# A change to a kernel

A Trainium2 kernel in raw Bass. Each change is traced through the code before it is run; then its result is given, and at the end why.

## The inputs

From the reference program:

~~~python
D_MODEL = 1024
BATCH = 1
SEQ = 512
DEPTH = 4
CHUNK = 64
N_MIXERS = 3
CONV_A_WIDTH = 31
CONV_C_WIDTH = 3
SGU_BLOCK = 128
SGU_HEADS = 8
SGU_WIDTH = 2 * D_MODEL
SGU_GROUP = SGU_WIDTH // SGU_HEADS
D_FF = -(-8 * D_MODEL // (3 * 256)) * 256
D_PLE = 256
ALPHA = (2 * DEPTH) ** 0.25
BETA = (8 * DEPTH) ** -0.25
LN_EPS = 1e-5
N_A = (DEPTH + 2) // 3
N_B = (DEPTH + 1) // 3
N_C = DEPTH // 3
kernel_name = "interleaved_conv_sgu_shortconv_deepnorm_trunk"
_drawn_inputs = setup_inputs
def setup_inputs(seed: int = 0) -> dict:
    key = jax.random.key(seed)
    ks = jax.random.split(key, 32)
    f32 = jnp.float32
    def nrm(k, shape, scale):
        return jax.random.normal(k, shape, f32) * scale
    D, E = D_MODEL, SGU_WIDTH
    return {
        "x": nrm(ks[0], (BATCH, SEQ, D), 1.0),
        "p": nrm(ks[1], (DEPTH, BATCH, SEQ, D_PLE), 1.0),
        "a_w_pw1": nrm(ks[2], (N_A, D, 2 * D), D ** -0.5),
        "a_b_pw1": nrm(ks[3], (N_A, 2 * D), 0.02),
        "a_w_dw": nrm(ks[4], (N_A, CONV_A_WIDTH, D), CONV_A_WIDTH ** -0.5),
        "a_b_dw": nrm(ks[5], (N_A, D), 0.02),
        "a_ln_g": 1.0 + nrm(ks[6], (N_A, D), 0.02),
        "a_ln_b": nrm(ks[7], (N_A, D), 0.02),
        "a_w_pw2": nrm(ks[8], (N_A, D, D), BETA * D ** -0.5),
        "b_w_in": nrm(ks[9], (N_B, D, 2 * E), D ** -0.5),
        "b_b_in": nrm(ks[10], (N_B, 2 * E), 0.02),
        "b_ln_g": 1.0 + nrm(ks[11], (N_B, E), 0.02),
        "b_ln_b": nrm(ks[12], (N_B, E), 0.02),
        "b_w_s": nrm(ks[13], (N_B, SGU_HEADS, SGU_BLOCK, SGU_BLOCK), SGU_BLOCK ** -0.5),
        "b_b_s": 1.0 + nrm(ks[14], (N_B, SGU_HEADS, SGU_BLOCK), 0.02),
        "b_w_out": nrm(ks[15], (N_B, E, D), BETA * E ** -0.5),
        "c_w_in": nrm(ks[16], (N_C, D, 3 * D), D ** -0.5),
        "c_w_conv": nrm(ks[17], (N_C, CONV_C_WIDTH, D), CONV_C_WIDTH ** -0.5),
        "c_w_out": nrm(ks[18], (N_C, D, D), BETA * D ** -0.5),
        "ln1_g": 1.0 + nrm(ks[19], (DEPTH, D), 0.02),
        "ln1_b": nrm(ks[20], (DEPTH, D), 0.02),
        "ln2_g": 1.0 + nrm(ks[21], (DEPTH, D), 0.02),
        "ln2_b": nrm(ks[22], (DEPTH, D), 0.02),
        "ffn_w_gate": nrm(ks[23], (DEPTH, D, D_FF), D ** -0.5),
        "ffn_w_up": nrm(ks[24], (DEPTH, D, D_FF), D ** -0.5),
        "ffn_w_down": nrm(ks[25], (DEPTH, D_FF, D), BETA * D_FF ** -0.5),
        "ple_w_gate": nrm(ks[26], (DEPTH, D, D), D ** -0.5),
        "ple_w_proj": nrm(ks[27], (DEPTH, D_PLE, D), D_PLE ** -0.5),
        "ple_norm_g": 1.0 + nrm(ks[28], (DEPTH, D), 0.02),
    }
def setup_inputs(seed=0):
    import zlib
    import numpy as np
    out = dict(_drawn_inputs(seed))
    spreads = {}
    factors = {'a_b_pw1': 8.0,
     'a_b_dw': 8.0,
     'a_ln_g': 54.896,
     'a_ln_b': 55.532,
     'b_b_in': 8.0,
     'b_ln_g': 64.0,
     'b_ln_b': 64.0,
     'b_b_s': 64.0,
     'ple_norm_g': 3.228,
     'ln1_g': 3.374,
     'ln1_b': 3.429,
     'ln2_g': 3.327,
     'ln2_b': 3.459}
    for name, (base, spread) in spreads.items():
        noise = np.random.default_rng([zlib.crc32(name.encode()), seed]).standard_normal(out[name].shape)
        drawn = base * np.exp(spread * noise) if base else spread * noise
        out[name] = __import__('jax').numpy.asarray(drawn.astype(out[name].dtype))
    for name, factor in factors.items():
        out[name] = (out[name] * factor).astype(out[name].dtype)
    return out
~~~

## The kernel

This version passes the check below. Parts that the changes do not touch are left out, as marked.

~~~python
from contextlib import ExitStack
import concourse.bass as bass
from concourse import mybir
ALU = mybir.AluOpType
ACT = mybir.ActivationFunctionType
F32 = mybir.dt.float32
F32R = mybir.dt.float32r
P = 128
BANK = 512
D_MODEL = 1024
SEQ = 512
DEPTH = 4
CHUNK = 64
TAPS_A = 31
TAPS_C = 3
TAPS_PE = 16
SGU_BLOCK = 128
SGU_HEADS = 8
SGU_WIDTH = 2 * D_MODEL
D_FF = 2816
D_PLE = 256
ALPHA = (2 * DEPTH) ** 0.25
EPS = 1e-5
DT = D_MODEL // P
FT = D_FF // P
ET = SGU_WIDTH // P
TT = SEQ // P
PAD = TAPS_A - 1
UK = 2
RING = 4
TILES = 4
LEAD = RING
class Group:
    def __init__(self, stage, index, g, unit, units, mark):
        self.stage, self.index, self.g, self.unit, self.units, self.mark = stage, index, g, unit, units, mark
# ... lines 36 to 39 left out
    def end(self):
        return self.mark + self.units - 1 + TILES
class Stage:
    def __init__(self, kind, layer, k_tiles):
        self.kind, self.layer, self.k_tiles = kind, layer, k_tiles
        self.groups = []
        self.src0 = self.gate0 = self.prod0 = self.norm = self.out0 = self.stats_g = None
# ... lines 47 to 58 stand in the diff
            at["unit"] += grp.units
            at["mark"] = grp.end()
            if gated or kind == "ple_gate":
                at["gate"] += 1 if gated else 2
            if gated or kind == "short_gate":
                at["prod"] += 1
            freed[grp.g] = {
                "conv_in": ("prod_ready", at["prod"]), "short_in": ("prod_ready", at["prod"]),
                "ffn_in": ("prod_ready", at["prod"]), "short_gate": ("prod_ready", at["prod"]),
                "ple_gate": ("gate_ready", at["gate"]), "ple_proj": ("proj_freed", 2 * layer + i + 1),
                "sgu_u": ("gelu_u", i + 1), "sgu_v": ("vsum_ready", i + 1),
                "mixer_out": (("ysum_ready", at["norm"] + 1), ("z_ready", 5 * at["norm"] + 5))[i % 2],
                "ffn_out": (("ysum_ready", at["norm"] + 1), ("z_ready", 5 * at["norm"] + 5))[i % 2],
            }[kind]
        stages.append(s)
        return s
    def norm(s):
        s.norm, s.stats_g = at["norm"], at["g"]
# ... lines 77 to 80 left out
    def write(s, tiles=DT):
        s.out0 = at["x"]
        at["x"] += tiles
    for layer in range(DEPTH):
        width = DT
        if layer % 3 == 0:
            s = stage("conv_in", layer, DT, 4)
            s.taps_g = at["g"]
            freed[at["g"]] = ("taps_added", TILES * (layer // 3 + 1))
# ... lines 90 to 101 stand in the diff
            width = ET
            write(s, ET)
# ... lines 104 to 122 left out
def trunk(nc, ins, out):
    stages, totals, freed = plan()
# ... lines 125 to 128 left out
    with ctx:
# ... lines 130 to 140 left out
        a_hi, a_at = sb("a_hi", DT * SEQ, F32R)
        a_lo, _ = sb("a_lo", DT * SEQ, F32R)
        a_f32 = also("a_f32", 2 * DT * SEQ, F32, a_at)
        h_hi, h_at = sb("h_hi", FT * SEQ, F32R)
        h_lo, _ = sb("h_lo", FT * SEQ, F32R)
        h_f32 = also("h_f32", 2 * FT * SEQ, F32, h_at)
        tmp, _ = sb("tmp", 6 * SEQ)
        mean, _ = sb("mean", SEQ)
# ... lines 149 to 152 left out
        ident, _ = sb("ident", P)
        ones, _ = sb("ones", P)
# ... lines 155 to 157 left out
        psum = ctx.enter_context(nc.psum_tensor("psum", [P, 8 * BANK], F32))
# ... lines 159 to 161 left out
        def tiles(t, m, n=1, width=SEQ):
            return t[:, m * width:(m + n) * width]
        def tile3(t, m, n, width=SEQ):
            return tiles(t, m, n, width).rearrange("p (n s) -> p n s", n=n)
        def many(ap, n):
            return ap.rearrange("p (o w) -> p o w", o=1).broadcast_to([P, n, ap.shape[1]])
        def bank(g, j, n=1):
            b = (g % 2) * TILES + j
            return psum[:, b * BANK:(b + n) * BANK]
        def banks3(g, j, n):
            return bank(g, j, n).rearrange("p (n s) -> p n s", n=n)
        def col(name, vec, m=0):
            c = ROW0[name] + vec * DT + m
            return prm[:, c:c + 1]
        HL = FT
# ... lines 177 to 179 left out
        CONV_Y = HL + 8
        PROJ = 8
        PROJ_SQ = HL + 8
        V_BIAS, ROW_SUM, B_S, W_T, W_S = HL + 10, HL + 14, HL + 16, HL + 18, HL + 20
# ... lines 184 to 190 left out
        def following(s):
            return stages[stages.index(s) + 1]
        def ffn_in(layer):
            return next(s for s in stages if s.kind == "ffn_in" and s.layer == layer)
        def sem(name):
            return ctx.enter_context(nc.semaphore(name))
# ... lines 197 to 199 left out
        pe_done = sem("pe_done")
        x_hi_ready = sem("x_hi_ready")
        x_ready = sem("x_ready")
# ... lines 203 to 206 left out
        ysum_ready = sem("ysum_ready")
        centre_done = sem("centre_done")
# ... lines 209 to 214 stand in the diff
        var_ready = sem("var_ready")
        std_ready = sem("std_ready")
# ... lines 217 to 219 left out
        taps_done = sem("taps_done")
        taps_added = sem("taps_added")
# ... lines 222 to 232 left out
        gelu_u = sem("gelu_u")
        vsum_ready = sem("vsum_ready")
# ... lines 235 to 238 left out
        ws_t_done = sem("ws_t_done")
        ws_t_ready = sem("ws_t_ready")
        rowsum_done = sem("rowsum_done")
        rowsum_saved = sem("rowsum_saved")
        mix_done = sem("mix_done")
        uf_ready = sem("uf_ready")
        sgu_landed = sem("sgu_landed")
# ... lines 246 to 264 left out
            def add(self, ins_):
                ins_.then_inc(self.s, 1)
                self.n += 1
            def settle(self, back=0):
                if self.n > back:
                    self.eng.wait_ge(self.s, self.n - back)
# ... lines 271 to 294 left out
        def _(sp):
# ... lines 296 to 322 left out
            for s in stages:
# ... lines 324 to 345 left out
                for grp in s.groups:
                    for ku in range(grp.units):
                        u = grp.unit + ku
                        if s.kind == "ffn_out" and grp.index == 0 and ku == 9:
                            sp.wait_ge(pe_done, s.groups[0].mark)
                            sp.dma_start(p_raw.rearrange("p (t d) -> p t d", t=TT),
                                         ins["p"][s.layer, 0].rearrange("(t p) d -> p t d", p=P))\
# ... lines 353 to 359 stand in the diff
                            sp.dma_start(tiles(h_f32, B_S, 2), ins["b_b_s"].rearrange("a h t -> a (h t)")
                                         .broadcast_to([P, SGU_HEADS * SGU_BLOCK])).then_inc(sgu_landed, 16)
                            sp.dma_start(tiles(h_f32, W_S, 2).rearrange("p (h s) -> p h s", h=SGU_HEADS),
                                         ins["b_w_s"][0].rearrange("h t s -> t h s")).then_inc(sgu_landed, 16)
# ... lines 364 to 382 left out
        def _(pe):
# ... lines 384 to 399 left out
            def take_half(g):
                if g >= 2:
                    name, count = freed[g - 2]
                    pe.wait_ge(by_name[name], count)
                elif g == 1:
                    pe.wait_ge(prm_ready, 2)
# ... lines 406 to 410 left out
            def unit_by_k(s, grp, ku, waits):
                slot, by_token = (grp.unit + ku) % RING, s.kind == "sgu_v"
                for a in range(UK):
                    k = ku * UK + a
                    hi, lo = source(s, k)
                    if waits:
                        pe.wait_ge(x_hi_ready, s.src0 + k + 1)
                        for j in range(TILES):
                            st_hi, st_lo, mv_hi, mv_lo = operands(slot, a, j, hi, lo, by_token)
                            pe.matmul(bank(grp.g, j), st_lo, mv_hi, start=(k == 0), stop=False)
                            pe.matmul(bank(grp.g, j), st_hi, mv_hi, start=False, stop=False)
                        pe.wait_ge(x_ready, s.src0 + k + 1)
                        for j in range(TILES):
                            st_hi, st_lo, mv_hi, mv_lo = operands(slot, a, j, hi, lo, by_token)
                            done = pe.matmul(bank(grp.g, j), st_hi, mv_lo, start=False, stop=False)
                        continue
                    for j in range(TILES):
                        st_hi, st_lo, mv_hi, mv_lo = operands(slot, a, j, hi, lo, by_token)
                        pe.matmul(bank(grp.g, j), st_lo, mv_hi, start=(k == 0), stop=False)
                        pe.matmul(bank(grp.g, j), st_hi, mv_lo, start=False, stop=False)
                        done = pe.matmul(bank(grp.g, j), st_hi, mv_hi, start=False, stop=False)
                done.then_inc(pe_done, 1)
            def unit_by_tile(s, grp, ku, waits):
                slot, by_token = (grp.unit + ku) % RING, s.kind == "sgu_v"
                if waits:
                    pe.wait_ge(x_ready, s.src0 + (ku + 1) * UK)
                for j in range(TILES):
                    for a in range(UK):
                        k = ku * UK + a
                        st_hi, st_lo, mv_hi, mv_lo = operands(slot, a, j, *source(s, k), by_token)
# ... lines 441 to 444 left out
            def source(s, k):
# ... lines 446 to 453 left out
                return tiles(a_hi, k), tiles(a_lo, k)
            def centre(s):
# ... lines 456 to 479 stand in the diff
                else:
                    pe.wait_ge(pt_ready, 2 * s.layer + k)
                o = bank(s.stats_g, 3)
                for t in range(TT):
                    last = pe.transpose(o[:, t * P:(t + 1) * P], p_raw[:, t * D_PLE + k * P:t * D_PLE + (k + 1) * P],
                                        ident[:, :])
                last.then_inc(pt_done, 1)
            def group(s, grp, u0):
                for ku in range(grp.units):
                    pe.wait_ge(lo_ready, u0 + (ku + 1))
                    if s.kind == "ffn_out" and grp.index == 0:
                        pe.wait_ge(hidden_ready, len(ffn_in(s.layer).groups) * s.layer + ku + 1)
                    if s.kind == "ple_proj" and grp.index == 0:
                        pe.wait_ge(pt_ready, 2 * (s.layer + 1))
                    waits = grp.index == 0 and s.kind not in ("ffn_out", "ple_proj")
                    (unit_by_tile if ku == grp.units - 1 else unit_by_k)(s, grp, ku, waits)
                    if grp.index == 1 and s.kind in ("mixer_out", "ffn_out"):
                        if ku == 1:
# ... lines 498 to 505 stand in the diff
                        pe.wait_ge(rms_sums, s.layer + 1)
                        take_half(grp.g + 1)
                        pe.matmul(bank(grp.g + 1, 0), ones[:, :], tiles(h_f32, PROJ_SQ), start=True, stop=True)\
                            .then_inc(rms_done, 1)
            for s in stages:
                for grp in s.groups[:1] if s.kind == "ffn_in" else s.groups:
                    if s.kind == "ple_gate" and grp.index == 1:
                        pe.wait_ge(rms_var, s.layer + 1)
# ... lines 514 to 526 stand in the diff
                        for grp in s.groups[1:3]:
                            pe.wait_ge(prod_ready, it * 2 + (s.prod0 + grp.index - 1))
                            group(s, grp, it * per + grp.unit)
                if s.kind == "conv_in":
                    take_half(s.taps_g)
                    for i in range(TILES):
                        pe.wait_ge(prod_ready, s.prod0 + 3 + i // 2)
                        pe.wait_ge(diag_ready, TILES * (s.layer // 3) + i + 1)
                        for k in range(TAPS_PE):
# ... lines 536 to 555 stand in the diff
                        if f % TILES == 0:
                            take_half(g)
                        head = f * P // (SGU_WIDTH // SGU_HEADS)
                        for t in range(TT):
                            last = pe.matmul(bank(g, f % TILES)[:, t * P:(t + 1) * P],
# ... lines 561 to 573 left out
        def _(act):
# ... lines 575 to 586 left out
            def split_to(end):
                for u in range(split_end[0], min(end, totals["unit"])):
                    split(u % RING, 32 * (u // RING + 1), used[u - RING] if u >= RING else None)
                split_end[0] = max(end, split_end[0])
# ... lines 591 to 601 left out
            def norm_first(s, z):
                n = s.norm
                act.wait_ge(centre_done, n + 1)
                act.activation(mean[:, :], bank(s.stats_g, 0), ACT.Copy, scale=2.0).then_inc(centre_saved, 1)
                if s.kind == "ffn_out":
                    embed(s, 0)
                act.wait_ge(z_ready, 5 * n + 1)
                act.activation(tiles(tmp, 0, 4), z(0, 4), ACT.Square).then_inc(sq_ready, 1)
            def embed(s, k):
                act.wait_ge(pt_done, 2 * s.layer + k + 1)
# ... lines 612 to 625 stand in the diff
                act.activation(var[:, :], var[:, :], ACT.Sqrt).then_inc(std_ready, 1)
            def norm_finish(s, z, func, gain, bias, vec, out_hi):
                n = s.norm
                for m in range(DT):
                    act.wait_ge(norm_ready, DT * n + m + 1)
                    if s.kind == "ffn_out" and m == 6:
                        act.wait_ge(pe_done, following(s).groups[1].end())
                    affine = {"bias": col(bias, vec, m), "scale": col(gain, vec, m)}
                    act.activation(tiles(out_hi, m), z(m, 1), func, **affine).then_inc(x_hi_ready, 1)
                    act.wait_ge(x_hi_ready, s.out0 + m + 1)
# ... lines 636 to 641 stand in the diff
            def ffn_in_epilogue(grp, marks, prods, hidden):
                gate = tiles(tmp, 2 * (grp.g % 2), 2)
                act.wait_ge(pe_done, marks + grp.units + 1)
                act.activation(gate, bank(grp.g, 0, 2), ACT.Silu).then_inc(gate_ready, 1)
                act.wait_ge(prod_ready, prods)
                act.copy(h_hi[:, hidden], tiles(tmp, 4, 2)).then_inc(prod_hi, 1)
            def epilogue(s, grp):
# ... lines 649 to 670 left out
                if s.kind == "short_gate":
                    act.wait_ge(prod_ready, s.prod0 + grp.index + 1)
                    for m in range(TILES * grp.index, TILES * (grp.index + 1)):
                        act.copy(tiles(a_hi, m), tiles(h_f32, CONV_Y + m)).then_inc(x_hi_ready, 1)
                if s.kind == "sgu_u":
                    for j in range(TILES):
                        f = TILES * grp.index + j
                        act.wait_ge(pe_done, grp.tile(j))
# ... lines 679 to 684 stand in the diff
                    act.activation(vq, vq, ACT.Gelu_apprx_tanh).then_inc(gelu_v, 1)
# ... lines 686 to 699 stand in the diff
                        if s.kind == "ffn_out":
                            proj_squares(following(s), 0)
# ... lines 702 to 709 stand in the diff
                        act.wait_ge(rms_var, s.layer + 1)
# ... lines 711 to 713 left out
                    for h in range(2):
                        act.wait_ge(pe_done, grp.tile(2 * h + 1))
                        act.activation(tiles(tmp, 2 * h, 2), bank(g, 2 * h, 2), ACT.Sigmoid).then_inc(gate_ready, 1)
# ... lines 717 to 719 left out
            def proj_squares(s, i):
                act.wait_ge(proj_freed, 2 * s.layer + i + 1)
                act.activation(tiles(h_f32, PROJ_SQ + TILES * i, 4), tiles(h_f32, PROJ + TILES * i, 4), ACT.Square)\
                    .then_inc(proj_sq, 1)
# ... lines 724 to 747 left out
        def _(dve):
# ... lines 749 to 753 left out
            def lo_of(ready, count, out_lo, x, out_hi):
                dve.wait_ge(ready, count)
                dve.tensor_tensor(out_lo, x, out_hi.bitcast(F32), ALU.subtract).then_inc(x_ready, 1)
            for m in range(DT):
                lo_of(x_hi_ready, m + 1, tiles(h_lo, m), tiles(xf, m), tiles(h_hi, m))
# ... lines 759 to 782 stand in the diff
                        ins_ = dve.tensor_tensor(z(TILES + j, 1), bank(grp.g, j), z(TILES + j, 1), ALU.add)
# ... lines 784 to 804 stand in the diff
                dve.wait_ge(std_ready, n + 1)
                own.add(dve.reciprocal(rstd[:, :], var[:, :]))
            def norm_finish(s, z, out_hi, out_lo):
                n = s.norm
                for m in range(DT + 1):
                    if m < DT:
                        own.add(dve.tensor_tensor(z(m, 1), z(m, 1), mean[:, :], ALU.subtract))
                        own.settle()
# ... lines 813 to 818 stand in the diff
                if grp.index == 0:
                    for h in range(2):
# ... lines 821 to 827 stand in the diff
                                                     many(mean[:, :], 4), ALU.mult, ALU.subtract))
                    if s.kind == "ffn_out":
# ... lines 830 to 840 left out
            def embed(s, k):
                dve.wait_ge(pt_hi_ready, 2 * s.layer + k + 1)
                dve.tensor_tensor(tiles(pt_lo, k), bank(s.stats_g, 3), tiles(pt_hi, k).bitcast(F32), ALU.subtract)\
                   .then_inc(pt_ready, 1)
# ... lines 845 to 860 stand in the diff
            def gated_input(s, grp):
                gate = tiles(tmp, 2 * (grp.g % 2), 2)
                dve.wait_ge(gate_ready, s.gate0 + grp.index + 1)
                for i in range(2):
                    m = 2 * grp.index + i
                    ins_ = dve.scalar_tensor_tensor(conv_x[:, m, PAD:PAD + SEQ], bank(grp.g, i),
                                                    col("a_b_pw1", 2 * (s.layer // 3), m), tiles(gate, i),
                                                    ALU.add, ALU.mult)
                    own.add(ins_) if i == 0 else ins_.then_inc(prod_ready, 1)
                dve.wait_ge(prod_ready, s.prod0 + grp.index + 1)
# ... lines 871 to 881 left out
            def epilogue(s, grp):
# ... lines 883 to 886 left out
                if s.kind == "short_in":
                    m0 = 2 * grp.index
                    dve.wait_ge(gate_ready, s.gate0 + grp.index + 1)
                    dve.wait_ge(pe_done, grp.end())
                    dve.tensor_tensor(conv_x[:, m0:m0 + 2, PAD:PAD + SEQ], banks3(g, 2, 2),
# ... lines 892 to 922 stand in the diff
                    dve.wait_ge(pe_done, grp.end())
                    dve.tensor_tensor(y4, y4, bank(g, 0, 4), ALU.mult).then_inc(prod_ready, 1)
# ... lines 925 to 942 stand in the diff
                        dve.wait_ge(rowsum_saved, 1)
                    dve.wait_ge(gelu_v, q + 1)
# ... lines 945 to 955 stand in the diff
                    own.settle()
                    own.add(dve.tensor_tensor(tiles(h_f32, sq, 2), tiles(h_f32, sq, 2), tiles(h_f32, sq + 2, 2), ALU.add))
                    own.settle()
                    dve.tensor_tensor(tiles(h_f32, sq), tiles(h_f32, sq), tiles(h_f32, sq + 1), ALU.add).then_inc(rms_sums, 1)
                if s.kind == "ple_gate":
# ... lines 961 to 969 left out
                    for j in range(TILES + 1):
                        m = TILES * grp.index + j
                        if j < TILES:
# ... lines 973 to 976 left out
                            own.settle()
# ... lines 978 to 984 stand in the diff
                    own.add(dve.bn_aggr(small[:, 96 + 2 * t:98 + 2 * t], small[:, t * 24:(t + 1) * 24]))
                own.settle()
                dve.tensor_scalar(small[:, 104:108], mv[:, :, 1], EPS, None, ALU.add).then_inc(vvar_ready, 1)
                dve.wait_ge(vstd_ready, 1)
                own.add(dve.reciprocal(small[:, 108:112], small[:, 104:108]))
                own.settle()
                own.add(dve.scalar_tensor_tensor(small[:, 112:116], mv[:, :, 0], -1.0, small[:, 108:112],
                                                 ALU.mult, ALU.mult))
                own.settle()
# ... lines 994 to 1013 stand in the diff
                    if f >= 1:
                        _, low, m = u_tile(f - 1)
                        hi = tiles(h_hi, f - 1) if f - 1 < DT else tiles(h_lo, f - 1 - DT)
                        lo_of(x_hi_ready, s.out0 + f, tiles(low, m), tiles(tmp, 4 + (f - 1) % 2), hi)
            for s in stages:
# ... lines 1019 to 1022 left out
                first, total = s.groups[0], len(s.groups)
# ... lines 1024 to 1048 left out
~~~

## The check

Each version is built for the chip and then run in the instruction-level simulator with its race detector on. The run must end, and the outputs must be finite and agree with the reference within bounds. A version can fail by a data race, a semaphore race, a deadlock, NaN or inf, wrong values, a read of memory that it has not written, or a refusal by the build. The simulator fills memory that was never written with NaN and refuses most reads of bytes that still belong to an earlier tile.

## Change 1, to the kernel above

~~~diff
--- before.py
+++ after.py
@@ -47,12 +47,13 @@
 def plan():
     stages, freed = [], {}
     at = {"unit": 0, "g": 0, "mark": 0, "norm": 0, "x": DT, "gate": 0, "prod": 0}
-    def stage(kind, layer, k_tiles, n_groups, source=DT):
+    def stage(kind, layer, k_tiles, n_groups, source=DT, skip=None):
         s = Stage(kind, layer, k_tiles)
         s.src0 = at["x"] - source
         s.gate0, s.prod0 = at["gate"], at["prod"]
         gated = kind in ("conv_in", "short_in", "ffn_in")
         for i in range(n_groups):
+            at["g"] += i == skip
             grp = Group(s, i, at["g"], at["unit"], k_tiles // UK, at["mark"])
             s.groups.append(grp)
             at["g"] += 1
@@ -90,12 +91,11 @@
             at["g"] += 1
             norm(s)
         elif layer % 3 == 1:
-            stage("sgu_u", layer, DT, 4)
-            table_g = at["g"]
-            freed[table_g] = ("rowsum_saved", 1)
-            at["g"] += 1
-            s = stage("sgu_v", layer, DT, 4)
-            s.table_g, s.mix_g = table_g, at["g"]
+            s = stage("sgu_v", layer, DT, 4, skip=1)
+            s.table_g = s.groups[0].g + 1
+            freed[s.table_g] = ("rowsum_saved", 1)
+            s = stage("sgu_u", layer, DT, 4)
+            s.mix_g = at["g"]
             for q in range(ET // TILES):
                 freed[at["g"] + q] = ("uf_ready", TILES * (q + 1))
             at["g"] += ET // TILES
@@ -209,6 +209,7 @@
         centre_saved = sem("centre_saved")
         z_ready = sem("z_ready")
         sq_ready = sem("sq_ready")
+        part_summed = sem("part_summed")
         sums_ready = sem("sums_ready")
         stats_done = sem("stats_done")
         mean_saved = sem("mean_saved")
@@ -353,7 +354,7 @@
                               .then_inc(p_landed, 16)
                         load(u % RING, u // RING, u - RING + 1 if u >= RING else None,
                              view, ku * UK, [c + st * grp.index for c, st in parts])
-                        if s.kind == "sgu_u" and grp.index == 2 and ku == 0:
+                        if s.kind == "sgu_v" and grp.index == 1 and ku == 3:
                             sp.wait_ge(pe_done, s.groups[0].mark)
                             sp.dma_start(tiles(h_f32, V_BIAS, 4), ins["b_b_in"][0:1, SGU_WIDTH:2 * SGU_WIDTH]
                                          .broadcast_to([P, SGU_WIDTH])).then_inc(sgu_landed, 16)
@@ -456,24 +457,18 @@
                 pe.wait_ge(ysum_ready, s.norm + 1)
                 take_half(s.stats_g)
                 pe.matmul(bank(s.stats_g, 0), ones_r[:, :], ysum[:, :], start=True, stop=True).then_inc(centre_done, 1)
-            def stats(s, part):
+            def stats(s):
                 n = s.norm
                 sum_z, sum_sq = bank(s.stats_g, 1), bank(s.stats_g, 2)
-                if part == 0:
-                    pe.wait_ge(sums_ready, 4 * n + 1)
-                    pe.matmul(sum_z, ones[:, :], tiles(tmp, 4), start=True, stop=False).then_inc(stats_done, 1)
-                    pe.wait_ge(sums_ready, 4 * n + 2)
-                    pe.matmul(sum_sq, ones[:, :], tiles(tmp, 0), start=True, stop=False).then_inc(stats_done, 1)
-                    return
                 z7 = tiles(h_f32, CONV_Y + DT - 1) if s.kind == "conv_in" else tiles(xf, DT - 1)
-                pe.wait_ge(sums_ready, 4 * n + 3)
-                pe.matmul(sum_z, ones[:, :], tiles(tmp, 4), start=False, stop=False)
+                pe.wait_ge(sums_ready, 2 * n + 1)
+                pe.matmul(sum_z, ones[:, :], tiles(tmp, 5), start=True, stop=False)
                 pe.wait_ge(z_ready, 5 * n + 5)
                 pe.matmul(sum_z, ones[:, :], z7, start=False, stop=True).then_inc(stats_done, 1)
                 pe.wait_ge(sq_ready, 5 * n + 5)
-                pe.matmul(sum_sq, ones[:, :], tiles(tmp, 3), start=False, stop=False)
-                pe.wait_ge(sums_ready, 4 * n + 4)
-                pe.matmul(sum_sq, ones[:, :], tiles(tmp, 0), start=False, stop=True).then_inc(stats_done, 1)
+                pe.matmul(sum_sq, ones[:, :], tiles(tmp, 3), start=True, stop=False)
+                pe.wait_ge(sums_ready, 2 * n + 2)
+                pe.matmul(sum_sq, ones[:, :], tiles(tmp, 4), start=False, stop=True).then_inc(stats_done, 1)
             def embed(s, k):
                 if k == 0:
                     pe.wait_ge(p_landed, 16 * (s.layer + 1))
@@ -498,8 +493,6 @@
                             centre(s)
                         if ku == 2 and s.kind == "ffn_out":
                             embed(s, 0)
-                        if ku == 3:
-                            stats(s, 0)
                         if ku == 5 and s.kind == "ffn_out":
                             embed(s, 1)
                     if s.kind == "ple_gate" and grp.index == 0 and ku == 2:
@@ -514,13 +507,20 @@
                     take_half(grp.g)
                     group(s, grp, grp.unit)
                     if s.kind == "sgu_v" and grp.index == 0:
+                        take_half(s.table_g)
+                        pe.wait_ge(sgu_landed, 48)
+                        for h in range(SGU_HEADS):
+                            last = pe.transpose(bank(s.table_g, 0, 2)[:, h * P:(h + 1) * P],
+                                                tiles(h_f32, W_S, 2)[:, h * P:(h + 1) * P], ident[:, :])
+                        last.then_inc(ws_t_done, 1)
+                    if s.kind == "sgu_v" and grp.index == 1:
                         pe.wait_ge(ws_t_ready, 1)
                         for i in range(2):
                             last = pe.matmul(bank(s.table_g, 2 + i), ones[:, :], tiles(h_f32, W_T + i),
                                              start=True, stop=True)
                         last.then_inc(rowsum_done, 1)
                     if s.kind == "ple_proj" and grp.index == 0:
-                        stats(stages[stages.index(s) - 1], 1)
+                        stats(stages[stages.index(s) - 1])
                 if s.kind == "ffn_in":
                     per = 2 * s.groups[0].units
                     with pe.Fori(0, (len(s.groups) - 1) // 2) as it:
@@ -536,20 +536,12 @@
                             last = pe.matmul(bank(s.taps_g, i), diag[:, i, k, :], conv_x[:, TILES + i, k:k + SEQ],
                                              start=(k == 0), stop=(k == TAPS_PE - 1))
                         last.then_inc(taps_done, 1)
-                    centre(s)
-                    stats(s, 0)
-                    stats(s, 1)
+                        if i == 1:
+                            centre(s)
+                    stats(s)
                 if s.kind == "mixer_out":
-                    stats(s, 1)
+                    stats(s)
                 if s.kind == "sgu_u":
-                    g = following(s).table_g
-                    take_half(g)
-                    pe.wait_ge(sgu_landed, 48)
-                    for h in range(SGU_HEADS):
-                        last = pe.transpose(bank(g, 0, 2)[:, h * P:(h + 1) * P],
-                                            tiles(h_f32, W_S, 2)[:, h * P:(h + 1) * P], ident[:, :])
-                    last.then_inc(ws_t_done, 1)
-                if s.kind == "sgu_v":
                     pe.wait_ge(v_ready, TT)
                     for f in range(ET):
                         g = s.mix_g + f // TILES
@@ -612,14 +604,14 @@
                 act.copy(tiles(pt_hi, k), bank(s.stats_g, 3)).then_inc(pt_hi_ready, 1)
             def norm_second(s, z):
                 n = s.norm
-                act.wait_ge(stats_done, 4 * n + 2)
+                act.wait_ge(part_summed, n + 1)
                 for j in range(TILES):
                     act.wait_ge(z_ready, 5 * n + 2 + j)
                     act.activation(tiles(tmp, j), z(TILES + j, 1), ACT.Square).then_inc(sq_ready, 1)
             def norm_root(s):
                 n = s.norm
                 load_sqrt()
-                act.wait_ge(stats_done, 4 * n + 3)
+                act.wait_ge(stats_done, 2 * n + 1)
                 act.activation(var[:, :], bank(s.stats_g, 1), ACT.Square).then_inc(mean_saved, 1)
                 act.copy(mean[:, :], bank(s.stats_g, 1)).then_inc(mean_saved, 1)
                 act.wait_ge(var_ready, n + 1)
@@ -636,6 +628,8 @@
                     act.activation(z(m, 1), z(m, 1), func, **affine).then_inc(affine_ready, 1)
                     if s.kind == "ffn_out" and m in (2, 4):
                         split_to(split_end[0] + 1)
+                    if s.kind == "ffn_out" and m == 5:
+                        proj_squares(following(s), 1)
             def hi_of(ready, count, out, tile):
                 act.wait_ge(ready, count)
                 act.copy(out, tile).then_inc(x_hi_ready, 1)
@@ -679,6 +673,10 @@
                         ins_ = act.activation(tiles(h_f32, u_tile(f)[0]), bank(g, j), ACT.Gelu_apprx_tanh,
                                               bias=col("b_b_in", f // DT, f % DT))
                         own.add(ins_) if j < TILES - 1 else ins_.then_inc(gelu_u, 1)
+                    if grp.index == 3:
+                        for f in range(ET):
+                            out = tiles(h_hi, f) if f < DT else tiles(h_lo, f - DT)
+                            hi_of(uf_ready, f + 1, out, tiles(tmp, 4 + f % 2))
                 if s.kind == "sgu_v":
                     act.wait_ge(vsum_ready, grp.index + 1)
                     vq = v[:, :, grp.index * BANK:(grp.index + 1) * BANK]
@@ -686,14 +684,11 @@
                     if grp.index == 3:
                         act.wait_ge(vvar_ready, 1)
                         act.activation(small[:, 104:108], small[:, 104:108], ACT.Sqrt).then_inc(vstd_ready, 1)
-                        for f in range(ET):
-                            out = tiles(h_hi, f) if f < DT else tiles(h_lo, f - DT)
-                            hi_of(uf_ready, f + 1, out, tiles(tmp, 4 + f % 2))
                 if s.kind in ("mixer_out", "ffn_out"):
                     if grp.index == 0:
                         norm_first(s, z)
                         if s.kind == "ffn_out":
-                            split_to(s.groups[1].unit + 6)
+                            split_to(s.groups[1].unit + 8)
                             embed(s, 1)
                     else:
                         norm_second(s, z)
@@ -702,8 +697,6 @@
                         norm_root(s)
                         which = "ln1" if s.kind == "mixer_out" else "ln2"
                         norm_finish(s, z, ACT.Identity, which + "_g", which + "_b", s.layer, a_hi)
-                if s.kind == "ple_proj" and grp.index == 1:
-                    proj_squares(s, 1)
                 if s.kind == "ple_gate":
                     if grp.index == 0:
                         load_sqrt()
@@ -759,24 +752,30 @@
             dve.wait_ge(prm_ready, 2)
             def three(ap, n):
                 return ap.rearrange("p (n s) -> p n s", n=n)
-            def norm_centre(s, z):
+            def norm_centre_sum(z):
                 own.settle()
                 own.add(dve.tensor_tensor(tiles(tmp, 4, 2), z(0, 2), z(2, 2), ALU.add))
                 own.settle()
                 dve.tensor_tensor(ysum[:, :], tiles(tmp, 4), tiles(tmp, 5), ALU.add).then_inc(ysum_ready, 1)
-                dve.wait_ge(centre_saved, s.norm + 1)
             def norm_sums(s, z):
                 n = s.norm
                 dve.wait_ge(z_ready, 5 * n + 1)
                 own.add(dve.tensor_tensor(tiles(tmp, 4, 2), z(0, 2), z(2, 2), ALU.add))
                 own.settle()
-                dve.tensor_tensor(tiles(tmp, 4), tiles(tmp, 4), tiles(tmp, 5), ALU.add).then_inc(sums_ready, 1)
+                own.add(dve.tensor_tensor(tiles(tmp, 5), tiles(tmp, 4), tiles(tmp, 5), ALU.add))
                 dve.wait_ge(sq_ready, 5 * n + 1)
                 own.add(dve.tensor_tensor(tiles(tmp, 0, 2), tiles(tmp, 0, 2), tiles(tmp, 2, 2), ALU.add))
                 own.settle()
-                dve.tensor_tensor(tiles(tmp, 0), tiles(tmp, 0), tiles(tmp, 1), ALU.add).then_inc(sums_ready, 1)
+                dve.tensor_tensor(tiles(tmp, 4), tiles(tmp, 0), tiles(tmp, 1), ALU.add).then_inc(part_summed, 1)
             def norm_last(s, z, grp):
                 n = s.norm
+                sum_z, sum_sq = tiles(tmp, 5), tiles(tmp, 4)
+                dve.wait_ge(part_summed, n + 1)
+                own.settle()
+                def add(total, what, done=None):
+                    own.settle()
+                    ins_ = dve.tensor_tensor(total, total, what, ALU.add)
+                    own.add(ins_) if done is None else ins_.then_inc(done, 1)
                 for j in range(TILES):
                     if grp is not None:
                         dve.wait_ge(pe_done, grp.tile(j))
@@ -784,21 +783,17 @@
                     else:
                         ins_ = dve.tensor_tensor(z(TILES + j, 1), z(TILES + j, 1), mean[:, :], ALU.subtract)
                     ins_.then_inc(z_ready, 1)
-                    if j == 1:
-                        dve.wait_ge(stats_done, 4 * n + 1)
-                        dve.wait_ge(z_ready, 5 * n + 3)
-                        own.add(dve.tensor_tensor(tiles(tmp, 4), z(TILES, 1), z(TILES + 1, 1), ALU.add))
-                    if j == 2:
-                        dve.wait_ge(z_ready, 5 * n + 4)
-                        own.settle()
-                        dve.tensor_tensor(tiles(tmp, 4), tiles(tmp, 4), z(TILES + 2, 1), ALU.add).then_inc(sums_ready, 1)
+                    if j >= 1:
+                        dve.wait_ge(z_ready, 5 * n + 1 + j)
+                        add(sum_z, z(TILES + j - 1, 1), sums_ready if j == 3 else None)
+                    if j >= 2:
+                        dve.wait_ge(sq_ready, 5 * n + j)
+                        add(sum_sq, tiles(tmp, j - 2))
                 dve.wait_ge(sq_ready, 5 * n + 4)
-                own.add(dve.tensor_tensor(tiles(tmp, 0), tiles(tmp, 0), tiles(tmp, 1), ALU.add))
-                own.settle()
-                dve.tensor_tensor(tiles(tmp, 0), tiles(tmp, 0), tiles(tmp, 2), ALU.add).then_inc(sums_ready, 1)
+                add(sum_sq, tiles(tmp, 2), sums_ready)
             def norm_root(s):
                 n = s.norm
-                dve.wait_ge(stats_done, 4 * n + 4)
+                dve.wait_ge(stats_done, 2 * n + 2)
                 dve.wait_ge(mean_saved, 2 * n + 2)
                 dve.scalar_tensor_tensor(var[:, :], bank(s.stats_g, 2), EPS, var[:, :], ALU.add, ALU.subtract)\
                    .then_inc(var_ready, 1)
@@ -813,6 +808,8 @@
                         dve.tensor_tensor(z(m, 1), z(m, 1), rstd[:, :], ALU.mult).then_inc(norm_ready, 1)
                     if m >= 1:
                         lo_of(affine_ready, DT * n + m, tiles(out_lo, m - 1), z(m - 1, 1), tiles(out_hi, m - 1))
+                    if s.kind == "ffn_out" and m == 4:
+                        proj_out(following(s), 1)
             def residual_norm(s, grp):
                 z = lambda m, n: tiles(xf, m, n)
                 n = s.norm
@@ -821,7 +818,8 @@
                         dve.wait_ge(pe_done, grp.tile(2 * h + 1))
                         own.add(dve.scalar_tensor_tensor(z(2 * h, 2), z(2 * h, 2), ALPHA, bank(grp.g, 2 * h, 2),
                                                          ALU.mult, ALU.add))
-                    norm_centre(s, z)
+                    norm_centre_sum(z)
+                    dve.wait_ge(centre_saved, s.norm + 1)
                     dve.tensor_tensor(three(z(0, 4), 4), three(z(0, 4), 4), many(mean[:, :], 4), ALU.subtract)\
                        .then_inc(z_ready, 1)
                     own.add(dve.scalar_tensor_tensor(three(z(4, 4), 4), three(z(4, 4), 4), ALPHA,
@@ -845,16 +843,16 @@
             def proj_out(s, i):
                 dve.wait_ge(pe_done, s.groups[i].end())
                 dve.tensor_copy(tiles(h_f32, PROJ + TILES * i, 4), bank(s.groups[i].g, 0, 4)).then_inc(proj_freed, 1)
-            def convolve(s, m0, w_name, w0, first, taps, bias):
-                for k in range(first, taps):
+            def convolve(s, m0, w_name, w0, first, end, taps, bias, fresh=True):
+                for k in range(first, end):
                     for m in (m0, m0 + 1):
                         x = conv_x[:, m, PAD - taps + 1 + k:PAD - taps + 1 + k + SEQ]
                         y = tiles(h_f32, CONV_Y + m)
                         w = col(w_name, w0 + k, m)
                         own.settle(back=1)
-                        if k == first and bias is not None:
+                        if k == first and fresh and bias is not None:
                             own.add(dve.tensor_scalar(y, x, w, col(bias, s.layer // 3, m), ALU.mult, ALU.add))
-                        elif k == first:
+                        elif k == first and fresh:
                             own.add(dve.tensor_scalar(y, x, w, None, ALU.mult))
                         else:
                             own.add(dve.scalar_tensor_tensor(y, x, w, y, ALU.mult, ALU.add))
@@ -892,31 +890,40 @@
                                       three(tiles(tmp, 2 * (g % 2), 2), 2), ALU.mult).then_inc(prod_ready, 1)
                     dve.wait_ge(prod_ready, s.prod0 + grp.index + 1)
                     own.settle()
-                    convolve(s, m0, "c_w_conv", 0, 0, TAPS_C, None)
+                    convolve(s, m0, "c_w_conv", 0, 0, TAPS_C, TAPS_C, None)
                 if s.kind == "conv_in":
-                    for q in ((0,), (1, 2), (), (3,))[grp.index]:
-                        gated_input(s, s.groups[q])
-                    own.settle()
+                    y = lambda m, n: tiles(h_f32, CONV_Y + m, n)
                     w = ("a_w_dw", s.layer // 3 * TAPS_A)
-                    if grp.index < 2:
-                        convolve(s, 2 * grp.index, *w, 0, TAPS_A, "a_b_dw")
-                if s.kind == "conv_in" and grp.index == 3:
-                    for m in (4, 6):
-                        convolve(s, m, *w, TAPS_PE, TAPS_A, "a_b_dw")
-                    for i in range(TILES):
-                        y = tiles(h_f32, CONV_Y + TILES + i)
-                        dve.wait_ge(taps_done, TILES * (s.layer // 3) + i + 1)
+                    if grp.index == 0:
+                        gated_input(s, s.groups[0])
                         own.settle()
-                        dve.tensor_tensor(y, y, bank(s.taps_g, i), ALU.add).then_inc(taps_added, 1)
-                    dve.wait_ge(taps_added, TILES * (s.layer // 3 + 1))
-                    y = lambda m, n: tiles(h_f32, CONV_Y + m, n)
-                    norm_centre(s, y)
-                    dve.tensor_tensor(three(y(0, 4), 4), three(y(0, 4), 4), many(mean[:, :], 4), ALU.subtract)\
-                       .then_inc(z_ready, 1)
-                    norm_sums(s, y)
-                    norm_last(s, y, None)
-                    norm_root(s)
-                    norm_finish(s, y, a_hi, a_lo)
+                        convolve(s, 0, *w, 0, 18, TAPS_A, "a_b_dw")
+                        gated_input(s, s.groups[1])
+                        convolve(s, 0, *w, 18, TAPS_A, TAPS_A, "a_b_dw", fresh=False)
+                        own.settle()
+                        convolve(s, 2, *w, 0, 4, TAPS_A, "a_b_dw")
+                    if grp.index == 2:
+                        gated_input(s, s.groups[2])
+                        convolve(s, 2, *w, 4, TAPS_A, TAPS_A, "a_b_dw", fresh=False)
+                        norm_centre_sum(y)
+                    if grp.index == 3:
+                        gated_input(s, s.groups[3])
+                        own.settle()
+                        for m in (4, 6):
+                            convolve(s, m, *w, TAPS_PE, TAPS_A, TAPS_A, "a_b_dw")
+                        dve.wait_ge(centre_saved, s.norm + 1)
+                        dve.tensor_tensor(three(y(0, 4), 4), three(y(0, 4), 4), many(mean[:, :], 4), ALU.subtract)\
+                           .then_inc(z_ready, 1)
+                        for i in range(TILES):
+                            dve.wait_ge(taps_done, TILES * (s.layer // 3) + i + 1)
+                            own.settle()
+                            dve.tensor_tensor(y(TILES + i, 1), y(TILES + i, 1), bank(s.taps_g, i), ALU.add)\
+                               .then_inc(taps_added, 1)
+                        norm_sums(s, y)
+                        dve.wait_ge(taps_added, TILES * (s.layer // 3 + 1))
+                        norm_last(s, y, None)
+                        norm_root(s)
+                        norm_finish(s, y, a_hi, a_lo)
                 if s.kind == "short_gate":
                     own.settle()
                     y4 = tiles(h_f32, CONV_Y + TILES * grp.index, 4)
@@ -925,18 +932,20 @@
                     for m in range(TILES * grp.index, TILES * (grp.index + 1)):
                         lo_of(x_hi_ready, s.out0 + m + 1, tiles(a_lo, m), tiles(h_f32, CONV_Y + m), tiles(a_hi, m))
                 if s.kind == "sgu_v":
-                    if grp.index == 0:
+                    q = grp.index
+                    vq = v[:, :, q * BANK:(q + 1) * BANK]
+                    if q == 0:
+                        dve.wait_ge(sgu_landed, 48)
+                    dve.wait_ge(pe_done, grp.end())
+                    dve.tensor_tensor(vq, banks3(g, 0, 4), many(tiles(h_f32, V_BIAS + q), 4), ALU.add)\
+                       .then_inc(vsum_ready, 1)
+                    if q == 0:
                         dve.wait_ge(ws_t_done, 1)
                         own.add(dve.tensor_copy(tiles(h_f32, W_T, 2), bank(s.table_g, 0, 2)))
                         own.settle()
                         later = tiles(h_f32, W_T, 2).rearrange("p (h t) -> p h t", h=SGU_HEADS)[CHUNK:P, :, 0:CHUNK]
                         dve.memset(later, 0.0).then_inc(ws_t_ready, 1)
-                    q = grp.index
-                    vq = v[:, :, q * BANK:(q + 1) * BANK]
-                    dve.wait_ge(pe_done, grp.end())
-                    dve.tensor_tensor(vq, banks3(g, 0, 4), many(tiles(h_f32, V_BIAS + q), 4), ALU.add)\
-                       .then_inc(vsum_ready, 1)
-                    if q == 0:
+                    if q == 1:
                         dve.wait_ge(rowsum_done, 1)
                         dve.tensor_scalar(tiles(h_f32, ROW_SUM, 2), bank(s.table_g, 2, 2), float(D_MODEL), None,
                                           ALU.mult).then_inc(rowsum_saved, 1)
@@ -945,11 +954,12 @@
                     for t in range(TT):
                         own.add(dve.bn_stats(small[:, t * 24 + q * 6:t * 24 + q * 6 + 6], v[:, t, q * BANK:(q + 1) * BANK]))
                     if q == 3:
-                        sgu_mix(s)
+                        sgu_norm()
+                if s.kind == "sgu_u" and grp.index == 3:
+                    sgu_gate(s)
                 if s.kind in ("mixer_out", "ffn_out"):
                     residual_norm(s, grp)
                 if s.kind == "ple_proj" and grp.index == 1:
-                    proj_out(s, 1)
                     sq = PROJ_SQ
                     dve.wait_ge(proj_sq, 2 * s.layer + 2)
                     own.add(dve.tensor_tensor(tiles(h_f32, sq, 4), tiles(h_f32, sq, 4), tiles(h_f32, sq + 4, 4), ALU.add))
@@ -978,7 +988,7 @@
                             dve.tensor_tensor(tiles(xf, m), tiles(xf, m), tiles(tmp, j), ALU.add).then_inc(upd_ready, 1)
                         if j >= 1 and s.layer < DEPTH - 1:
                             lo_of(x_hi_ready, s.out0 + m, tiles(h_lo, m - 1), tiles(xf, m - 1), tiles(h_hi, m - 1))
-            def sgu_mix(s):
+            def sgu_norm():
                 own.settle()
                 mv = small[:, 96:104].rearrange("p (t c) -> p t c", t=TT)
                 for t in range(TT):
@@ -994,20 +1004,24 @@
                 for t in range(TT):
                     dve.tensor_scalar(v[:, t, :], v[:, t, :], small[:, 108 + t:109 + t], small[:, 112 + t:113 + t],
                                       ALU.mult, ALU.add).then_inc(v_ready, 1)
+                for f in range(ET):
+                    head = f * P // (SGU_WIDTH // SGU_HEADS)
+                    own.add(dve.scalar_tensor_tensor(
+                        shift_of(f), tiles(h_f32, ROW_SUM, 2)[:, head * P:(head + 1) * P], col("b_ln_b", f // DT, f % DT),
+                        tiles(h_f32, B_S, 2)[:, head * P:(head + 1) * P], ALU.mult, ALU.add))
+            def shift_of(f):
+                return tiles(h_f32, V_BIAS, 4)[:, f * P:(f + 1) * P]
+            def sgu_gate(s):
+                dve.wait_ge(gelu_u, 4)
+                own.settle()
                 for f in range(ET + 1):
                     if f < ET:
                         g = s.mix_g + f // TILES
-                        head = f * P // (SGU_WIDTH // SGU_HEADS)
-                        shift = tmp[:, 3 * SEQ + (f % TILES) * P:3 * SEQ + (f % TILES + 1) * P]
-                        own.add(dve.scalar_tensor_tensor(
-                            shift, tiles(h_f32, ROW_SUM, 2)[:, head * P:(head + 1) * P], col("b_ln_b", f // DT, f % DT),
-                            tiles(h_f32, B_S, 2)[:, head * P:(head + 1) * P], ALU.mult, ALU.add))
-                        own.settle()
                         dve.wait_ge(mix_done, f + 1)
                         uf = tiles(tmp, 4 + f % 2)
                         own.add(dve.scalar_tensor_tensor(
                             uf.rearrange("p (t c) -> p t c", t=TT), bank(g, f % TILES).rearrange("p (t c) -> p t c", t=TT),
-                            col("b_ln_g", f // DT, f % DT), many(shift, TT), ALU.mult, ALU.add))
+                            col("b_ln_g", f // DT, f % DT), many(shift_of(f), TT), ALU.mult, ALU.add))
                         own.settle()
                         dve.tensor_tensor(uf, uf, tiles(h_f32, u_tile(f)[0]), ALU.mult).then_inc(uf_ready, 1)
                         dve.wait_ge(uf_ready, f + 1)
~~~

### Trace

1. Diff in order.
 - `stage` gains `skip`, which shifts `at["g"]` once.
 - `sgu_v` now precedes `sgu_u`. The table half is `groups[0].g + 1`, and `mix_g` sits on `sgu_u`.
 - `part_summed` is a new semaphore.
 - SP issues the three SGU loads (V_BIAS, B_S, W_S) at `sgu_v` group 1, ku 3.
 - PE `stats` is one piece with two `sums_ready` and two `stats_done` counts. The table transposes follow v0, the row sums follow v1, `centre` runs inside the tap loop, and the mix follows `sgu_u`.
 - ACT: `norm_second`, `norm_root`, `proj_squares(…, 1)` at m == 5, the split limit +8, and `hi_of` moved to `sgu_u` group 3.
 - DVE: `norm_centre_sum`, `norm_sums`, `norm_last`, `proj_out(…, 1)` at m == 4, the convolution cut into pieces, `sgu_norm`/`sgu_gate`, and shifts kept in the V_BIAS tiles.

2. PSUM halves of the SGU. With v0 at G: table G+1, v1 G+2, v2 G+3, v3 G+4, u0..u3 G+5..G+8, mix G+9..G+12. v2 takes `freed[G+1]` = `rowsum_saved` 1. PE does the row sums after v1, and DVE saves them at q == 1 before waiting for `gelu_v`. u0 takes `vsum_ready` 3, u2 takes `gelu_u` 1, mix takes `gelu_u` 3, then 4, then `uf_ready` 4. No cycle appears.

3. SGU loads. SP reaches v1 ku 3, unit U+7, whose load needs only count U+4. PE waits for `sgu_landed` 48 after v0, that is after U+3. SP's `pe_done` wait is the mark before v0, already met. No deadlock. V_BIAS (HL+10..13) overlaps PROJ_SQ, whose PE reader, the rms matmul, precedes that mark. DVE now has its own `dve.wait_ge(sgu_landed, 48)` before reading V_BIAS.

4. Shifts. `shift_of(15)` ends at column 2048 of four 512-wide tiles, so it fits. The last bias read is the q = 3 sum, and `gelu_v` 4 comes after it. `sgu_gate` begins with `own.settle()`. This closes.

5. Norm sums for norm n. tmp 5 holds z0..z3, tmp 4 their squares, then `part_summed` n+1. ACT overwrites tmp 0..3 only after that. The loop:
 - j = 1: waits z_ready 5n+2 and adds z4.
 - j = 2: adds z5, then tmp 0 after sq_ready 5n+2.
 - j = 3: adds z6 with `sums_ready` 2n+1, then tmp 1.
 - tail: adds tmp 2 with `sums_ready` 2n+2.
 PE adds z7 and tmp 3. Every term appears once, each chain has start and stop, and the banks are 1 and 2. This closes.

6. Convolution. Taps 0..17, then 18..30 with `fresh=False` on tiles 0, 1. Taps 0..3, then 4..30 on tiles 2, 3. After `gated_input(1)` adds one own instruction, `settle(back=1)` still covers tap 17 of both tiles. `centre` at i == 1 needs `ysum_ready`, produced after group 2, and `prod_ready` of group 3. Neither depends on later PE work. `centre_saved` is waited for before tmp 4, 5 are reused. This closes.

7. PLE part. DVE at m == 4 waits for the end of ple_proj group 1, and ACT at m == 5 waits for `proj_freed`. ACT already waited for that same PE point at m == 6. The +8 limit needs PE units 0..3 of ffn_out group 1, which need only `ysum_ready`, `centre` and embed(0), all supplied earlier. No cycle is visible.

8. New first consumer of the layer input. `waits = grp.index == 0 and s.kind not in ("ffn_out", "ple_proj")` is true for v0. Which waits guard its operands? `unit_by_k` runs for ku 0..2, k = 0..5:
 `pe.wait_ge(x_hi_ready, s.src0 + k + 1)`
 `pe.matmul(bank(grp.g, j), st_lo, mv_hi, …)`
 `pe.matmul(bank(grp.g, j), st_hi, mv_hi, …)`
 and only then `pe.wait_ge(x_ready, s.src0 + k + 1)`. This order suits stages in which x is the moving operand, with only the last product using `mv_lo`.

9. For `sgu_v`, `by_token` is true. Its result is read as [token, 512 channels]: `banks3(g, 0, 4)` is added to `many(tiles(h_f32, V_BIAS + q), 4)`, a bias along the free axis equal on all partitions. The Trainium skill's TensorE page gives a matmul as lhsT.T @ rhs, so output partitions come from the stationary operand. Tokens on partitions mean x is stationary, and `st_lo` is x's low part. The body of `operands` is left out, but this orientation and the names fix it.

10. Does an earlier wait cover x's low part? Before the change `sgu_u` group 0 ran first with x moving and waited for `x_ready` on all eight tiles, so v0 found them finished. That stage now runs later. `take_half(G)` waits for a `gate_ready` count of ple_gate, an ACT increment on the sigmoid, before the product and the low part are made. `lo_ready` concerns weights. Neither orders x's low part for k = 2..5.

11. Trip k = 4. PE has waited for `x_ready` src0+4 and `x_hi_ready` src0+5. The producer in ple_gate group 1 is `lo_of(x_hi_ready, s.out0 + m, tiles(h_lo, m - 1), …)`: DVE writes h_lo tile 4 only after the very `x_hi_ready` count that releases PE. The PE read of h_lo tile 4 and the DVE write are therefore both released by one ACT increment, with nothing between them. Trips k = 2..5 have the same gap. Trips k = 6, 7 run in `unit_by_tile`, which waits for `x_ready` first. Stale h_lo bytes may also spoil values, but the unordered pair comes first.

12. Weighing: halves, counts, sums and PLE ordering close. The low-part read in v0 has, for k = 2..5, no ordering on any schedule and sits in layer 1, ahead of any output comparison. The forecast is a data race on h_lo between the PE matmul with `st_lo` and the DVE subtraction writing it. The remaining doubt is the unprinted `operands`.

Verdict before the run: it fails with a data race (chance of passing: 7 in 100).

### Result

The version failed with a data race.

~~~text
RaceCondition: Single-core race (core 0)
READ(h_lo_57) without proper synchronization with prior op WRITE(h_lo_57) which is DVE instruction #391, but this READ is only synchronized with DVE instructions through #390.
Prior Instruction I-12780 : DVE TensorTensor wait:S[x_hi_ready]>=35 out=[dt.float32r@h_lo_57_set+1024:[[11264, 128], [1, 512]]] in=[dt.float32@xf_52_set+1024:[[4096, 128], [1, 512]], dt.float32@h_hi_56_set+1024:[[11264, 128], [1, 512]]] op=AluOpType.subtract  update:S[x_ready]++1
Current Instruction I-3296 :  PE Matmult wait:S[x_hi_ready]>=35 out=[dt.float32@psum_set+2048:[[4096, 128], [1, 512]]] in=[dt.float32r@w_hi_50_set+1024:[[4096, 128], [1, 512]], dt.float32r@h_lo_57_set+1024:[[11264, 128], [1, 128]]] start_tensor_calc=False stop_tensor_calc=False tile_size=(128, 128) tile_position=(0, 0) 
~~~

## Trying a fix

Steps 8 to 11 found it. PE I-3296 and DVE #391 (I-12780) both wait for `x_hi_ready` 35, for h_lo at +1024. The `by_token` case must defer `st_lo` until `x_ready`; `mv_lo` is a weight, already covered by `lo_ready`.

~~~diff
--- before.py
+++ after.py
@@ -419,10 +419,12 @@
                         for j in range(TILES):
                             st_hi, st_lo, mv_hi, mv_lo = operands(slot, a, j, hi, lo, by_token)
-                            pe.matmul(bank(grp.g, j), st_lo, mv_hi, start=(k == 0), stop=False)
+                            early = (st_hi, mv_lo) if by_token else (st_lo, mv_hi)
+                            pe.matmul(bank(grp.g, j), *early, start=(k == 0), stop=False)
                             pe.matmul(bank(grp.g, j), st_hi, mv_hi, start=False, stop=False)
                         pe.wait_ge(x_ready, s.src0 + k + 1)
                         for j in range(TILES):
                             st_hi, st_lo, mv_hi, mv_lo = operands(slot, a, j, hi, lo, by_token)
-                            done = pe.matmul(bank(grp.g, j), st_hi, mv_lo, start=False, stop=False)
+                            late = (st_lo, mv_hi) if by_token else (st_hi, mv_lo)
+                            done = pe.matmul(bank(grp.g, j), *late, start=False, stop=False)
                         continue
                     for j in range(TILES):
~~~

Before `x_ready`, v0 now reads only x's high part and weights. The same three products are summed, `start` stays on the first, and each unit in `unit_by_k` still increments `pe_done` once. Other stages keep their order, and `unit_by_tile` already waits. The risk is a second fault hidden behind this one, in the reordered SGU aliases or in left-out lines; the halves, counts and norm sums seem to close, so a pass is likelier than not. Chance of passing: 80 in 100.

The patched version failed with a data race.

~~~text
RaceCondition: Single-core race (core 0)
WRITE(tmp_59) without proper synchronization with prior op READ(tmp_59) which is DVE instruction #459, but this WRITE is only synchronized with DVE instructions through #458.
Prior Instruction I-12888 : DVE TensorTensor wait:S[x_hi_ready]>=41 out=[dt.float32r@h_hi_56_set+4096:[[11264, 128], [1, 512]]] in=[dt.float32@tmp_59_set+2048:[[3072, 128], [1, 512]], dt.float32@h_hi_56_set:[[11264, 128], [1, 512]]] op=AluOpType.subtract  update:S[x_ready]++1
[cut]
~~~

### A second try, on top of the first

The h_lo race is gone; the first cause held, and a second fault it hid shows. The prior instruction, DVE #459 (I-12888), is the f = 1 `lo_of` in `sgu_gate`: it waits for `x_hi_ready` 41 and reads tmp +2048, tile 4. The current instruction is cut; by the code it is likely the f = 2 write of `uf`, the same tile. Its last DVE wait is `uf_ready` 2, reaching only the product before `lo_of`, #458. The old loop added the shift after `lo_of` and settled it; the change moved the shifts out, and that `own.settle()` went too. Each `uf` write has to follow the `lo_of` of tile f - 2, counted as `x_ready` `s.out0 + f - 1`. Waiting there is enough; the printed norm and convolution reuses keep their waits.

~~~diff
--- before.py
+++ after.py
@@ -1021,4 +1021,6 @@
                         g = s.mix_g + f // TILES
                         dve.wait_ge(mix_done, f + 1)
+                        if f >= 2:
+                            dve.wait_ge(x_ready, s.out0 + f - 1)
                         uf = tiles(tmp, 4 + f % 2)
                         own.add(dve.scalar_tensor_tensor(
~~~

`s.out0` is 40, so f = 2 waits for 41, the increment of #459 itself, and each later trip for the `lo_of` issued just before it. DVE alone raises `x_ready` and has already issued that instruction, so no deadlock comes from it. Layer 0's norms and v0 ran clean, which supports the rest. What remains is a hidden fault in later layers, such as the short convolution, or wrong values. Chance of passing: 86 in 100.

The patched version passed the check.

The run confirms both patches together under the check; the patched version was not run on a chip, the first patch alone failed, and the second was never run without the first. The faults are cured: each low part is read after its `x_ready` count, and each `uf` write follows the earlier read of its tile. Only the overlap between `lo_of` and the next trip's `uf` write is given up, which the old `own.settle()` withheld too. Calling the cut second access the `uf` write was an inference from printed lines.

## Why change 1 failed

Two rules decide the case. `x_hi_ready` tells only of the high part, and the low part is made after it. Before the change `sgu_u` ran first, with x moving, and its waits for `x_ready` covered all eight tiles before `sgu_v` read them. The Trainium skill's big-picture page calls unsynced concurrent access to the same memory a real hazard, so on a chip the products could take stale low parts.

The second rule is that a tile may be overwritten only after its earlier reader is known to be done, also when both instructions are on DVE: the checker does not accept program order there. In the old gating loop the shift stood behind `lo_of`, and the settle of the shift ordered the read before the next write of `uf`. With the shift moved out, no settled instruction stood between them.

The trace in hindsight. The forecast of the first result was right, and steps 8 to 11 decided it. The trace used k = 4 where the message names k = 2, and it had said that k = 2..5 share the gap. The operand roles rested on the unprinted `operands`; the message settles them.

The trace missed the second race. Step 4 tested only where the shifts are stored and who reads them, and closed on the `own.settle()` at the start of `sgu_gate`. That one runs once, before the loop, while the one the change dropped ran on every trip and had also ordered the reuse of the two `tmp` tiles. The second run showed that the checker objects. Step 12 repeated the closure. The patched version orders the reuse with `dve.wait_ge(x_ready, s.out0 + f - 1)` for f >= 2.

To carry over. When stages swap places and a different one becomes first to read split high and low data, match each operand of its matmuls, by stationary or moving role, to the semaphore its writer signals. When an instruction moves out of a loop, list what its settle also ordered.
